# A change to a kernel

A Trainium2 kernel in Tile for eight cores. Each change is traced through the code before it is run; then its result is given, and at the end why.

## The inputs

From the reference program:

~~~python
D_MODEL = 2048
BATCH = 1
SEQ = 256
DEPTH = 1
HEAD_DIM = 128
SB_HEADS = 6
SB_BLOCK = 128
DIL_GROUPS = ((128, 1), (512, 4), (2048, 16))
DIL_HEADS_PER_GROUP = 2
DIL_HEADS = DIL_HEADS_PER_GROUP * len(DIL_GROUPS)
GLA_HEADS = 4
GLA_DK = 128
GLA_DV = 256
GLA_GATE_RANK = 16
GLA_GATE_TAU = 16.0
GLA_CHUNK = 64
N_BRANCH = 3
D_FF = -(-8 * D_MODEL // (3 * 256)) * 256
N_MOD = 6
EPS = 1e-6
SB_W = SB_HEADS * HEAD_DIM
DIL_W = DIL_HEADS * HEAD_DIM
DIL_OUT_W = DIL_HEADS_PER_GROUP * HEAD_DIM
GLA_QK_W = GLA_HEADS * GLA_DK
GLA_V_W = GLA_HEADS * GLA_DV
IN_SPLITS = (SB_W, SB_W, SB_W, DIL_W, DIL_W, DIL_W, GLA_QK_W, GLA_QK_W, GLA_V_W, GLA_V_W, GLA_GATE_RANK, N_BRANCH * D_MODEL)
IN_WIDTH = sum(IN_SPLITS)
kernel_name = "hybrid_sb_dilated_gla_adaln_block"
_drawn_inputs = setup_float32
def setup_float32(seed: int = 0) -> dict:
    key = jax.random.key(0)
    ks = jax.random.split(key, 20)
    L, D = DEPTH, D_MODEL
    def normal(k, shape, scale):
        return jax.random.normal(k, shape, jnp.float32) * scale
    return {
        "x": normal(ks[0], (BATCH, SEQ, D), 1.0),
        "c": normal(ks[1], (BATCH, D), 1.0),
        "w_ada": normal(ks[2], (L, D, N_MOD * D), 0.5 * D ** -0.5),
        "b_ada": normal(ks[3], (L, N_MOD * D), 0.02),
        "norm1_gain": 1.0 + normal(ks[4], (L, D), 0.02),
        "norm2_gain": 1.0 + normal(ks[5], (L, D), 0.02),
        "w_in": normal(ks[6], (L, D, IN_WIDTH), D ** -0.5),
        "sb_q_gain": 1.0 + normal(ks[7], (L, HEAD_DIM), 0.02),
        "sb_k_gain": 1.0 + normal(ks[8], (L, HEAD_DIM), 0.02),
        "dil_q_gain": 1.0 + normal(ks[9], (L, HEAD_DIM), 0.02),
        "dil_k_gain": 1.0 + normal(ks[10], (L, HEAD_DIM), 0.02),
        "w_gla_a": normal(ks[11], (L, GLA_GATE_RANK, GLA_QK_W), GLA_GATE_RANK ** -0.5),
        "b_gla_a": normal(ks[12], (L, GLA_QK_W), 0.02),
        "gla_out_gain": 1.0 + normal(ks[13], (L, GLA_DV), 0.02),
        "w_br_sb": normal(ks[14], (L, SB_W, D), SB_W ** -0.5),
        "w_br_dil": normal(ks[15], (L, DIL_OUT_W, D), DIL_OUT_W ** -0.5),
        "w_br_gla": normal(ks[16], (L, GLA_V_W, D), GLA_V_W ** -0.5),
        "w_out": normal(ks[17], (L, D, D), D ** -0.5),
        "w_ffn_in": normal(ks[18], (L, D, 2 * D_FF), D ** -0.5),
        "w_ffn_out": normal(ks[19], (L, D_FF, D), D_FF ** -0.5),
    }
def setup_float32(seed=0):
    import zlib
    import numpy as np
    out = dict(_drawn_inputs(seed))
    spreads = {}
    factors = {'norm1_gain': 8.0,
     'norm2_gain': 8.0,
     'sb_q_gain': 28.673,
     'sb_k_gain': 30.827,
     'dil_q_gain': 8.0,
     'dil_k_gain': 8.0,
     'w_gla_a': 2.965,
     'b_gla_a': 41.957,
     'gla_out_gain': 8.0}
    for name, (base, spread) in spreads.items():
        noise = np.random.default_rng([zlib.crc32(name.encode()), seed]).standard_normal(out[name].shape)
        drawn = base * np.exp(spread * noise) if base else spread * noise
        out[name] = __import__('jax').numpy.asarray(drawn.astype(out[name].dtype))
    for name, factor in factors.items():
        out[name] = (out[name] * factor).astype(out[name].dtype)
    return out
def setup_inputs():
    return {k: jnp.asarray(v).astype(jnp.bfloat16) for k, v in setup_float32(0).items()}
~~~

## The kernel

This version passes the check below. Parts that the changes do not touch are left out, as marked.

~~~python
from contextlib import ExitStack
import concourse.bass as bass
from concourse import mybir
C8 = ("core_a", "core_b", "hbm")
AF = mybir.ActivationFunctionType
ALU = mybir.AluOpType
AX = mybir.AxisListType
bf = mybir.dt.bfloat16
f32 = mybir.dt.float32
i32 = mybir.dt.int32
EPS = 1e-6
G = [list(range(8))]
DF = 5632
DFC = 704
GATE0 = 7696
def input_shard_spec():
    return {
        "w_br_sb": (None, None, C8),
        "w_br_dil": (None, None, C8),
        "w_br_gla": (None, None, C8),
        "w_out": (None, None, C8),
        "w_ffn_out": (None, C8, None),
        "norm2_gain": (None, C8),
    }
def kernel(tc, ins, outs):
    nc = tc.nc
    out = outs[0]
    V, S, P, T, SP = nc.vector, nc.scalar, nc.gpsimd, nc.tensor, nc.sync
    x = ins["x"][0]
    w_ada = ins["w_ada"][0]
    w_in = ins["w_in"][0]
    w_fi = ins["w_ffn_in"][0]
    w_fo = ins["w_ffn_out"][0]
    with tc.sbuf_pool(name="w", bufs=1) as wp, tc.sbuf_pool(name="s", bufs=1) as sp, \
# ... lines 35 to 38 left out
        def ps():
            cnt[0] += 1
            if pps[0] is not None and cnt[0] % 2:
                return pps[0].tile([128, 512], f32, name="pb")
            return pp.tile([128, 512], f32, name="ps")
        cur = [sp]
        tps = []
        class _TP:
            def tile(self, *a, **k):
                return tps[-1].tile(*a, **k)
# ... lines 49 to 51 left out
        def st(shape, name, dt=f32):
            return cur[-1].tile(shape, dt, name=name)
        ada_t = [wp.tile([128, 16, 256], bf, name=f"ada{i}") for i in range(4)]
        AW = wp.tile([128, 16, 1152], bf, name="AW")
        GW = wp.tile([128, 3, 16, 256], bf, name="GW")
        BR = wp.tile([128, 16, 256], bf, name="BR")
        WO = wp.tile([128, 16, 256], bf, name="WO")
        FI = wp.tile([128, 16, 1408], bf, name="FI")
        hist = []
        depth = [0]
        def ld(o, i, after=None):
            d = SP.dma_start(out=o, in_=i)
            if after is not None:
                tc.add_manual_dep(d.ins, after.ins.name,
                                  mybir.DependencyInfo(mybir.DependencyClass.Sync, mybir.DependencyReason.DATA))
            hist.append(d.ins)
            if depth[0] and len(hist) > depth[0]:
                tc.add_manual_dep(d.ins, hist[-1 - depth[0]].name,
                                  mybir.DependencyInfo(mybir.DependencyClass.Sync, mybir.DependencyReason.DATA))
        def kp(ap):
            return ap.rearrange("(k p) n -> p k n", p=128)
        apos = [0]
        def al(shape, dt=f32):
            n = 1
            for d in shape[1:]:
                n *= d
            w = n * (2 if dt == f32 else 1)
            v = FI[:].rearrange("p k n -> p (k n)")[:, 18432 - apos[0] - w:18432 - apos[0]]
            apos[0] += w
            if dt == f32:
                v = v.bitcast(f32)
            if len(shape) == 3:
                v = v.rearrange("p (a b) -> p a b", a=shape[1])
            return v
        cw = xpool.tile([16, 128], bf, name="cw")
        n1w = xpool.tile([16, 128], bf, name="n1w")
        ba = xpool.tile([6, 256], bf, name="ba")
        gw = xpool.tile([5, 128], bf, name="gw")
        ng = xpool.tile([2, 256], bf, name="ng")
        x32 = xpool.tile([128, 512], bf, name="x32")
# ... lines 92 to 94 left out
        S.dma_start(out=cw[:], in_=ins["c"].rearrange("o (k p) -> (o k) p", p=128))
        S.dma_start(out=n1w[:], in_=ins["norm1_gain"].rearrange("o (k p) -> (o k) p", p=128))
        def ldx(e, q):
            e.dma_start(out=xn[:, :, q * 512:(q + 1) * 512],
                        in_=x[:, q * 512:(q + 1) * 512].rearrange("(b p) d -> p b d", p=128))
        S.preload_act_table_set("natural_log_exp_and_others")
        pid = SP.partition_id()
        def load_ada(t, j, parts=2, after=None):
            src = kp(w_ada[:, bass.ds(pid * 256 + j * 2048, 256)])
            n = 16 // parts
            for i in range(parts):
                ld(t[:, i * n:(i + 1) * n, :], src[:, i * n:(i + 1) * n, :], after)
        SP.dma_start(out=x32[:], in_=x[bass.ds(pid * 32, 32), :].rearrange("t (q f) -> (t q) f", q=4))
        SP.dma_start(out=ba[:], in_=ins["b_ada"].rearrange("o (j n) -> (o j) n", j=6)[:, bass.ds(pid * 256, 256)])
        load_ada(ada_t[0], 1)
        m_ss = st([128, 1], "m_ss")
        junk = xpool.tile([128, 512], bf, name="junk")
        i_ss = S.activation(junk[:], x32[:], AF.Square, accum_out=m_ss[:])
        load_ada(ada_t[1], 0, 2, i_ss)
        ldx(SP, 0)
        pid = nc.partition_id()
        hd = pid % 4
        role = (7 - pid) // 4 * 3 + pid // 6 + pid // 7
        ET = mybir.EngineType
        tc.switch_hint({e: role for e in (ET.PE, ET.Activation, ET.DVE, ET.Pool, ET.SP)}, 4, "role")
        def late_loads():
            for i, nm in enumerate(("sb_q_gain", "sb_k_gain", "dil_q_gain", "dil_k_gain")):
                SP.dma_start(out=gw[i:i + 1, :], in_=ins[nm][:, :])
            SP.dma_start(out=ng[0:1, :], in_=ins["norm2_gain"][:, :])
            SP.dma_start(out=ng[1:2, :], in_=ins["gla_out_gain"][:, :])
            SP.dma_start(out=gw[4:5, :], in_=ins["b_gla_a"][:, bass.ds(hd * 128, 128)])
            SP.dma_start(out=wga_b[:], in_=ins["w_gla_a"][0][:, bass.ds(hd * 128, 128)])
            SP.dma_start(out=xs[:], in_=x[:, bass.ds(pid * 256, 256)].rearrange("(b p) d -> p b d", p=128))
        ones_f = st([128, 256], "ones_f")
        V.memset(ones_f[:], 1.0)
# ... lines 130 to 134 left out
        P.affine_select(out=id_f[:], in_=ones_f[:, 0:128], pattern=[[-1, 128]], compare_op=ALU.is_equal,
                        fill=0.0, base=0, channel_multiplier=1)
# ... lines 137 to 139 left out
        P.affine_select(out=sel[:], in_=ones_f[:, 0:32], pattern=[[-4, 32]], compare_op=ALU.is_ge,
                        fill=0.0, base=0, channel_multiplier=1)
        P.affine_select(out=sel[:], in_=sel[:], pattern=[[4, 32]], compare_op=ALU.is_ge,
                        fill=0.0, base=3, channel_multiplier=-1)
        mo = [st([128, 3, 128], f"mo{h}", bf) for h in range(2)]
        for h in range(2):
            P.memset(mo[h][:], 0.0)
        def ptb():
            return ps()[:].bitcast(bf)
# ... lines 149 to 152 left out
        ce = st([128, 16], "ce")
        S.activation(ce[:], cT[:], AF.Exp, scale=-1.0)
        V.tensor_scalar_add(ce[:], ce[:], 1.0)
        V.reciprocal(ce[:], ce[:])
# ... lines 157 to 165 left out
        def ada_mm(t):
            p = ps()
            for m in range(2):
                for k in range(16):
                    T.matmul(p[:, m:m + 1], lhsT=t[:, k, m * 128:(m + 1) * 128], rhs=sc[:, k:k + 1],
                             start=k == 0, stop=k == 15)
            return p
        def bada(j):
            return baT[:, j, :]
        def exchange(name, dst, src, hold=None, **pat):
            if hold is not None:
                tc.hold_ready_signals(G, hold.ins, stream=name)
            with tc.collective(replica_groups=G, shared_outs=[dst], sems=1, stream=name) as cc:
                (recv,) = cc.sems
                inc = cc.remote_dma_broadcast_einops(dst, src, remote_sem=recv, **pat)
                cc.wait_inc(recv, inc, acquire=[dst])
            return cc.last_trigger
        def allgather(name, dst, src, hold=None):
            return exchange(name, dst, src, hold, repeat="R p f -> S p R f")
        def alltoall(name, dst, src, hold=None):
            return exchange(name, dst, src, hold, rearrange="R p S f -> S p R f")
        e_ss = st([128, 8, 1], "e_ss")
        allgather("ss", e_ss[:], m_ss[:])
        m_ada = st([128, 4], "m_ada")
        e_ada = st([128, 8, 4], "e_ada")
        pj = ada_mm(ada_t[0])
        V.tensor_tensor(m_ada[:, 2:4], pj[:, 0:2], bada(1), op=ALU.add)
        smat = xpool.tile([128, 8, 32], f32, name="smat")
        L1 = st([128, 258], "L1")
        invr = xpool.tile([128, 256], f32, name="invr")
# ... lines 196 to 207 left out
        for tb in range(2):
            T.matmul(pS[:, 256 + tb:257 + tb], lhsT=smf[:, tb * 128:(tb + 1) * 128], rhs=ones_f[:, 0:1],
                     start=True, stop=True)
        S.activation(L1[:], pS[:, 0:258], AF.Ln, scale=1.0 / 2048, bias=eps_t[:])
        S.activation(invr[:], L1[:, 0:256], AF.Exp, scale=0.5)
        S.activation(rstd[:], L1[:], AF.Exp, scale=-0.5)
        pj = ada_mm(ada_t[1])
        V.tensor_tensor(m_ada[:, 0:2], pj[:, 0:2], bada(0), op=ALU.add)
        V.tensor_copy(xn[:, 0, 512:514], m_ada[:, 0:2])
        allgather("ada", e_ada[:], m_ada[:])
        def front():
            V.scalar_tensor_tensor(a1[:].rearrange("p (r m) -> p r m", r=8), e_ada[:, :, 2:4], 1.0,
                                   vT[:, 0:16].rearrange("p (r m) -> p r m", r=8), op0=ALU.add, op1=ALU.mult)
            V.tensor_copy(sh1[:].rearrange("p (r m) -> p r m", r=8), e_ada[:, :, 0:2])
        def late_vecs(pv):
            gTw = tp.tile([5, 128], f32, name="gTw")
            V.tensor_copy(gTw[:], gw[:])
            ngw = tp.tile([2, 256], f32, name="ngw")
            V.tensor_copy(ngw[:], ng[:])
            T.transpose(pv[:, 0:5], gTw[:], id_f[0:5, 0:5])
            for m in range(2):
                T.transpose(pv[:, 6 + 2 * m:8 + 2 * m], ngw[:, m * 128:(m + 1) * 128], id_f[0:2, 0:2])
            V.tensor_copy(gT[:], pv[:, 0:5])
            V.tensor_copy(nT[:], pv[:, 6:10].rearrange("p (m w) -> p w m", m=2))
        h = st([128, 16, 256], "h", bf)
        pxs = [None] * 4
        def xtrans(q):
            for kk in range(4):
                k = q * 4 + kk
                for tb in range(2):
                    T.transpose(pxs[q][:, kk * 256 + tb * 128:kk * 256 + (tb + 1) * 128],
                                xn[:, tb, k * 128:(k + 1) * 128], id_b[:])
        def make_h(q):
            for kk in range(4):
                k = q * 4 + kk
                t = tp.tile([128, 256], f32, name="ht")
                S.activation(t[:], invr[:], AF.Copy, scale=sh1[:, k:k + 1])
                V.scalar_tensor_tensor(h[:, k, :], pxs[q][:, kk * 256:(kk + 1) * 256], a1[:, k:k + 1], t[:],
                                       op0=ALU.mult, op1=ALU.add)
        sg = st([128, 3, 2, 256], "sg")
        def load_gates(bs=(0, 1, 2)):
            for b in bs:
                src = kp(w_in[:, bass.ds(pid * 256 + GATE0 + b * 2048, 256)])
                for i in range(2):
                    SP.dma_start(out=GW[:, b, i * 8:(i + 1) * 8, :], in_=src[:, i * 8:(i + 1) * 8, :])
        def gate(b, m):
            p = ps()
            for k in range(16):
                T.matmul(p[:, 0:256], lhsT=GW[:, b, k, m * 128:(m + 1) * 128], rhs=h[:, k, :], start=k == 0, stop=k == 15)
            g = tp.tile([128, 256], f32, name="gt")
            gi = V.tensor_tensor(g[:], p[:, 0:256], nrstd[:], op=ALU.mult)
            V.tensor_scalar_min(g[:], g[:], 43.0)
            S.activation(g[:], g[:], AF.Exp)
            S.activation(g[:], g[:], AF.Ln, bias=1.0)
            S.activation(sg[:, b, m, :], g[:], AF.Exp, scale=-1.0)
            return gi
        def wave(cols, first=False):
            if first:
                xe = ExitStack()
                xtp = xe.enter_context(tc.psum_pool(name="xt", bufs=4))
                for q in range(4):
                    pxs[q] = xtp.tile([128, 1024], bf, name="xt")
                xtrans(0)
                front()
                make_h(0)
                V.tensor_scalar_mul(nrstd[:], rstd[:, 0:256], -1.0)
                V.scalar_tensor_tensor(erow[:], invr[:], EPS, invr[:], op0=ALU.mult, op1=ALU.mult)
            pl = [pp.tile([128, 512], f32, name="ps") for _ in cols]
            for k in range(16):
                if first and k % 4 == 2 and k < 12:
                    xtrans(k // 4 + 1)
                    make_h(k // 4 + 1)
                for p, (lo, w) in zip(pl, cols):
                    T.matmul(p[0:w, 0:256], lhsT=AW[:, k, lo:lo + w], rhs=h[:, k, :], start=k == 0, stop=k == 15)
            if first:
                late_vecs(xtp.tile([128, 1024], bf, name="xt")[:].bitcast(f32))
                xe.close()
            return pl
        def vnat(lo, w, dst):
            for tb in range(2):
                p = ps()
                for k in range(16):
                    T.matmul(p[:, 0:w], lhsT=h[:, k, tb * 128:(tb + 1) * 128], rhs=AW[:, k, lo:lo + w],
                             start=k == 0, stop=k == 15)
                S.activation(dst[:, tb, :], p[:, 0:w], AF.Copy, scale=rstd[:, 256 + tb:257 + tb])
        def load_cols(pieces, cuts, wx=False):
            for n, (lo, hi) in enumerate(zip(cuts[:-1], cuts[1:])):
                for dlo, src in pieces:
                    SP.dma_start(out=AW[:, lo:hi, dlo:dlo + src.shape[1]], in_=kp(src)[:, lo:hi, :])
                if wx and n < 3:
                    ldx(SP, n + 1)
            if wx:
                late_loads()
        def load_attn(c):
            load_cols([(0, c(0, 0, 384)), (384, c(768, 0, 128))], (0, 2, 6, 10, 16), True)
            load_cols([(512, c(768, 128, 256))], (0, 4, 8, 10, 12, 16))
            load_cols([(768, c(1536, 0, 384))], (0, 2, 4, 6, 8, 10, 12, 14, 16))
            load_gates()
        def qk_ss(p):
            sq = tp.tile([128, 256], bf, name="sq")
            S.activation(sq[:], p[:, 0:256], AF.Square)
            p2 = ps2()
            T.matmul(p2[:, 0:256], lhsT=ones_b[:], rhs=sq[:], start=True, stop=False)
            T.matmul(p2[:, 0:256], lhsT=ones_b[:], rhs=erow[:], start=False, stop=True)
            return p2
        def qk_fin(p, p2, gain, qh):
            r = tp.tile([128, 256], f32, name="qkr")
            S.activation(r[:], p2[:, 0:256], AF.Ln, scale=1.0 / 128)
            S.activation(r[:], r[:], AF.Exp, scale=-0.5)
            V.scalar_tensor_tensor(qh, p[:, 0:256], gain, r[:], op0=ALU.mult, op1=ALU.mult)
        def ps2():
            return pps[0].tile([128, 512], f32, name="pb")
        def common_qkv(gcol, mid=None, setup=None):
            qk = al([128, 6, 256])
            pl = wave([(i * 128, 128) for i in range(4)], first=True)
            if setup is not None:
                setup()
            gq = st([128, 2], "gq")
            V.tensor_scalar_mul(gq[:, 0:1], gT[:, gcol:gcol + 1], 128.0 ** -0.5)
            V.tensor_copy(gq[:, 1:2], gT[:, gcol + 1:gcol + 2])
            open_ps(arm_pb)
            vv = st([128, 2, 384], "vv", bf)
            p45 = []
            for i in range(4, 6):
                p = ps2()
                for k in range(16):
                    T.matmul(p[:, 0:256], lhsT=AW[:, k, i * 128:(i + 1) * 128], rhs=h[:, k, :], start=k == 0, stop=k == 15)
                p45.append(p)
                for n in (2 * i - 8, 2 * i - 7):
                    p2 = qk_ss(pl[n])
                    qk_fin(pl[n], p2, gq[:, 1:2] if n >= 3 else gq[:, 0:1], qk[:, n, :])
            pv_ = []
            if mid is not None:
                for tb in range(2):
                    p2 = qk_ss(p45[tb])
                    qk_fin(p45[tb], p2, gq[:, 1:2], qk[:, 4 + tb, :])
                mid(qk)
            for tb in range(2):
                p = pp.tile([128, 512], f32, name="ps")
                for k in range(16):
                    T.matmul(p[:, 0:384], lhsT=h[:, k, tb * 128:(tb + 1) * 128], rhs=AW[:, k, 768:1152],
                             start=k == 0, stop=k == 15)
                if mid is None:
                    p2 = qk_ss(p45[tb])
                    qk_fin(p45[tb], p2, gq[:, 1:2], qk[:, 4 + tb, :])
                S.activation(vv[:, tb, :], p[:, 0:384], AF.Copy, scale=rstd[:, 256 + tb:257 + tb])
            return qk, vv
        def arm_sb():
            i = pid % 2
            def c(base, lo, n):
                return w_in[:, bass.ds(i * 384 + (base + lo), n)]
            load_attn(c)
            mlt = st([128, 128], "mlt")
            P.affine_select(out=mlt[:], in_=ones_f[:, 0:128], pattern=[[1, 128]], compare_op=ALU.is_gt,
# ... lines 362 to 368 left out
            U = st([128, 128], "U", bf)
# ... lines 370 to 373 left out
            def f_z(hh):
# ... lines 375 to 378 left out
                az = tp.tile([128, 384], f32, name="az")
                S.activation(az[:], z[:, 0:384], AF.Abs)
                S.activation(az[:], az[:], AF.Exp, scale=-1.0)
                S.activation(az[:], az[:], AF.Ln, bias=1.0)
                sps = tp.tile([128, 384], f32, name="sps")
                V.scalar_tensor_tensor(sps[:], z[:, 0:384], 0.0, az[:], op0=ALU.max, op1=ALU.add)
                lr = tp.tile([128, 384], bf, name="lr")
                V.tensor_tensor(lr[:], sps[:], nm[:].rearrange("p a b -> p (a b)"), op=ALU.mult)
                lb = tp.tile([128, 384], f32, name="lb")
                V.tensor_tensor(lb[:], z[:, 0:384], sps[:], op=ALU.subtract)
                st8[hh] = [lr, lb]
            def f_a(hh):
# ... lines 391 to 397 left out
                w = tp.tile([128, 384], bf, name="wsb")
                S.activation(w[:], lb[:], AF.Exp)
                wm = w[:].rearrange("p (a b) -> p a b", a=3)[:, 0:3:2, :]
                V.tensor_tensor(wm, wm, mltb[:].unsqueeze(1).to_broadcast([128, 2, 128]), op=ALU.mult)
                st8[hh] = w
            def f_o(hh):
                w = st8[hh]
                o = ps()
                vs = [vv[:, tb, hh * 128:(hh + 1) * 128] for tb in range(2)]
                T.matmul(o[:, 0:128], lhsT=vs[0], rhs=w[:, 0:128], start=True, stop=True)
                T.matmul(o[:, 128:256], lhsT=vs[0], rhs=w[:, 128:256], start=True, stop=False)
                T.matmul(o[:, 128:256], lhsT=vs[1], rhs=w[:, 256:384], start=False, stop=True)
                V.tensor_copy(mo[0][:, hh, :], o[:, 0:128])
                V.tensor_copy(mo[1][:, hh, :], o[:, 128:256])
            f_z(0)
            f_z(1)
            f_z(2)
            gate(0, 0)
            f_a(0)
            f_a(1)
            gate(0, 1)
            f_o(0)
            f_a(2)
            f_o(1)
            gate(1, 0)
            f_o(2)
        def arm_dil(i):
            def c(base, lo, n):
                return w_in[:, base + i * 384 + lo:base + i * 384 + lo + n]
            load_attn(lambda b_, lo, n: c(2304 + b_, lo, n))
            heads = [3 * i + n for n in range(3)]
            bias = al([128, 3, 256])
            PT = st([128, 3, 384], "PT", bf)
            prs = []
            def setup():
                di = st([128, 256], "di", i32)
                P.iota(di[:], pattern=[[-1, 256]], base=128, channel_multiplier=1)
                df = st([128, 256], "df")
                V.tensor_copy(df[:], di[:])
                dm = st([128, 256], "dm", i32)
                dmf = st([128, 256], "dmf")
                for n, hd_ in enumerate(heads):
                    sl = 2.0 ** (-8.0 * (hd_ + 1) / 6.0)
                    g = hd_ // 2
                    if g == 0:
                        V.tensor_scalar(dmf[:], df[:], 128.5, -1e30, op0=ALU.is_gt, op1=ALU.mult)
                    else:
                        V.tensor_single_scalar(dm[:], di[:], 3 if g == 1 else 15, op=ALU.bitwise_and)
                        V.tensor_copy(dmf[:], dm[:])
                        V.tensor_scalar(dmf[:], dmf[:], 0.5, -1e30, op0=ALU.is_gt, op1=ALU.mult)
# ... lines 448 to 450 left out
            ORD = (0, 2, 1)
            pair = i
            def attn(qk):
# ... lines 454 to 456 left out
                for tb in range(2):
                    W = 128 + 128 * tb
# ... lines 459 to 464 left out
                    pr = st([128, 3, W], f"pr{tb}", bf)
                    for q, (lo, hi) in enumerate(((0, 2), (2, 3))):
                        v = lg[:, lo:hi, :].rearrange("p g s -> p (g s)")
                        j = pair if q == 0 else 1 - pair
                        V.reduce_max(nmx[:, tb, j:j + 1], v, axis=AX.X, negate=True)
                        S.activation(v, v, AF.Exp, bias=nmx[:, tb, j:j + 1], accum_out=sm[:, tb, j:j + 1])
                        V.reciprocal(rc[:, tb, j:j + 1], sm[:, tb, j:j + 1])
                        V.tensor_scalar_mul(pr[:, lo:hi, :], lg[:, lo:hi, :], rc[:, tb, j:j + 1])
                    prs.append(pr)
                ls = st([128, 2, 2], "ls")
                S.activation(ls[:], sm[:], AF.Ln)
                V.tensor_tensor(ls[:], ls[:], nmx[:], op=ALU.subtract)
                for tb in range(2):
                    V.tensor_copy(mo[tb][:, 2, 0:2], ls[:, tb, :])
                    V.tensor_tensor(mo[tb][:, 2, 2:4], ls[:, tb, :], mo[tb][:, 2, 0:2], op=ALU.subtract)
                gate(0, 0)
                gate(0, 1)
                gate(1, 0)
            qk, vv = common_qkv(2, attn, setup)
            for tb in range(2):
                pq = ps()[:].bitcast(bf)
                n = 0
                for g in range(3):
                    for sb in range(tb + 1):
                        T.transpose(pq[:, n * 128:(n + 1) * 128], prs[tb][:, g, sb * 128:(sb + 1) * 128], id_b[:])
                        n += 1
                if tb == 0:
                    V.tensor_copy(PT[:, :, 0:128], pq[:, 0:384].rearrange("p (g t) -> p g t", g=3))
                else:
                    V.tensor_copy(PT[:, :, 128:384], pq[:, 0:768].rearrange("p (g t) -> p g t", g=3))
            for q, ns in enumerate(((0, 1), (2,))):
                j = pair if q == 0 else 1 - pair
                o = ps()
                for n in ns:
# ... lines 499 to 503 left out
                    for sb in range(2):
                        T.matmul(o[:, 128:256], lhsT=vv[:, sb, g * 128:(g + 1) * 128],
                                 rhs=PT[:, n, 128 + sb * 128:256 + sb * 128],
                                 start=n == ns[0] and sb == 0, stop=n == ns[-1] and sb == 1)
                for hf in range(2):
                    V.tensor_copy(mo[hf][:, j, :], o[:, hf * 128:hf * 128 + 128])
        def arm_gla():
            def c(base, n):
                return w_in[:, bass.ds(hd * n + base, n)]
            load_cols([(0, c(4608, 128)), (128, c(5120, 128)), (256, c(6656, 256))], (0, 2, 6, 10, 16), True)
            load_cols([(768, w_in[:, 7680:7696])], (0, 16))
            load_cols([(512, c(5632, 256))], (0, 2, 4, 6, 8, 10, 12, 14, 16))
            load_gates()
            LV = (64, 32, 16, 8)
            lq = {b: al([128, 256], bf) for b in LV}
            lk = {b: al([128, 256], bf) for b in LV}
            for b in LV:
                P.memset(lq[b][:], 0.0)
                P.memset(lk[b][:], 0.0)
            it = st([128, 128], "it", i32)
            is_ = st([128, 128], "is", i32)
            P.iota(it[:], pattern=[[1, 128]], base=0, channel_multiplier=0)
            P.iota(is_[:], pattern=[[0, 128]], base=0, channel_multiplier=1)
            V.tensor_tensor(it[:], it[:], is_[:], op=ALU.bitwise_xor)
            xf = st([128, 128], "xf")
# ... lines 529 to 545 left out
            R = rstd[:, 0:256]
# ... lines 547 to 561 left out
            S.activation(ab[:], la[:], AF.Abs)
            S.activation(ab[:], ab[:], AF.Exp, scale=-1.0)
            S.activation(ab[:], ab[:], AF.Ln, bias=1.0)
            V.scalar_tensor_tensor(la[:], la[:], 0.0, ab[:], op0=ALU.min, op1=ALU.subtract)
            V.tensor_scalar_max(la[:], la[:], -160.0)
            cum = st([128, 256], "cum")
            V.tensor_tensor_scan(cum[:], ones_f[:], la[:], 0.0, op0=ALU.mult, op1=ALU.add)
            vv = st([128, 2, 256], "vvg", bf)
            vnat(512, 256, vv)
            sig = al([128, 2, 256])
            V.tensor_scalar(sig[:], rs[:], -1.0, 43.0, op0=ALU.mult, op1=ALU.min)
            S.activation(sig[:], sig[:], AF.Exp)
            S.activation(sig[:], sig[:], AF.Ln, bias=1.0)
            S.activation(sig[:], sig[:], AF.Exp, scale=-1.0)
            V.tensor_tensor(rs[:], rs[:], sig[:], op=ALU.mult)
            gate(0, 0)
            gate(0, 1)
            D = tp.tile([128, 256], f32, name="Dl")
            V.tensor_scalar(D[:], cum[:], cum[:, 127:128], None, op0=ALU.subtract)
            E = D
            S.activation(E[:, 0:128], D[:, 0:128], AF.Exp, scale=-1.0 / 16)
            S.activation(E[:, 128:256], D[:, 128:256], AF.Exp, scale=1.0 / 16)
            l128 = st([128, 256], "l128", bf)
            V.tensor_tensor(l128[:, 0:128], E[:, 0:128], ks[:, 0:128], op=ALU.mult)
            V.tensor_tensor(l128[:, 128:256], E[:, 128:256], qs[:, 128:256], op=ALU.mult)
            s128 = ps()
            T.matmul(s128[:, 0:128], lhsT=l128[:, 0:128], rhs=l128[:, 128:256], start=True, stop=True)
            Sx = st([128, 128], "Sx", bf)
            V.tensor_copy(Sx[:], s128[:, 0:128])
            cv = cum[:].rearrange("p (n b) -> p n b", b=8)
            D0 = tp.tile([128, 256], f32, name="Dl")
            V.tensor_tensor(D0[:].rearrange("p (n b) -> p n b", b=8), cv, cv[:, :, 3:4].to_broadcast([128, 32, 8]),
                            op=ALU.subtract)
            E0 = al([128, 2, 256])
            S.activation(E0[:, 0, :], D0[:], AF.Exp, scale=1.0 / 16)
            S.activation(E0[:, 1, :], D0[:], AF.Exp, scale=-1.0 / 16)
            q0 = st([128, 256], "q0", bf)
            k0 = st([128, 256], "k0", bf)
# ... lines 600 to 608 left out
            for b in LV:
                n = 128 // b
                cv = cum[:].rearrange("p (n b) -> p n b", b=2 * b)
                Dl = tp.tile([128, 256], f32, name="Dl")
                Dv = Dl[:].rearrange("p (n b) -> p n b", b=2 * b)
                V.tensor_tensor(Dv, cv, cv[:, :, b - 1:b].to_broadcast([128, n, 2 * b]), op=ALU.subtract)
                S.activation(Dv[:, :, 0:b], Dv[:, :, 0:b], AF.Exp, scale=-1.0 / 16)
                S.activation(Dv[:, :, b:2 * b], Dv[:, :, b:2 * b], AF.Exp, scale=1.0 / 16)
                def hv(t, o):
                    return t[:].rearrange("p (n b) -> p n b", b=2 * b)[:, :, o:o + b]
# ... lines 619 to 624 left out
                tl = tp.tile([128, 2, 128], bf, name="tl")
                V.tensor_tensor(tl[:], pb[:, 0:256].rearrange("p (a b) -> p a b", a=2),
                                mk[b][:].unsqueeze(1).to_broadcast([128, 2, 128]), op=ALU.mult)
                P.tensor_tensor(Sd[:], Sd[:], tl[:], op=ALU.add)
            gate(1, 0)
            o = ps()
            for m in range(2):
# ... lines 632 to 640 left out
            ro = st([128, 256], "ro")
            S.activation(ro[:], ss[:, 0:256], AF.Ln, scale=1.0 / 256, bias=eps_t[:])
            S.activation(ro[:], ro[:], AF.Exp, scale=-0.5)
            for m in range(2):
                V.tensor_tensor(rs[:, m, :], rs[:, m, :], ro[:], op=ALU.mult)
                for hf in range(2):
                    V.scalar_tensor_tensor(mo[hf][:, m, :], o[:, m * 256 + hf * 128:m * 256 + hf * 128 + 128],
                                           nT[:, 1, m:m + 1], rs[:, m, hf * 128:(hf + 1) * 128],
                                           op0=ALU.mult, op1=ALU.mult)
        arm_pb = [None]
        def open_ps(a_):
            pps[0] = a_[0].enter_context(tc.psum_pool(name="pb", bufs=4))
        for arm in tc.Switch(role, 4, hint="role"):
            with tc.sbuf_pool(name=f"arm{arm}", bufs=1) as ap_, \
# ... lines 655 to 657 left out
                arm_pb[0] = ae
                pps[0] = None
                apos[0] = 0
                if arm == 3:
                    arm_gla()
                elif arm == 0:
                    arm_sb()
                else:
                    arm_dil(arm - 1)
                cur.pop()
# ... lines 668 to 674 left out
        for i in range(2):
            ld(BR[:, 8 + i * 4:12 + i * 4, :], kp(ins["w_br_gla"][0])[:, i * 4:i * 4 + 4, :])
        load_ada(ada_t[2], 2, 4)
        for i in range(4):
            ld(WO[:, i * 4:(i + 1) * 4, :], kp(ins["w_out"][0])[:, i * 4:(i + 1) * 4, :])
        load_ada(ada_t[3], 4, 4)
        load_ada(ada_t[0], 3, 4)
        gsrc = kp(w_fi[:, bass.ds(pid * DFC, DFC)])
        usrc = kp(w_fi[:, bass.ds(pid * DFC + DF, DFC)])
        FO = AW[:].rearrange("p k n -> p (k n)")[:, 0:12288].rearrange("p (c n) -> p c n", c=6)
        def load_fi(c, after):
            lo, w, g0, u0 = ((0, 256, 0, 640), (256, 384, 256, 896), (640, 64, 1280, 1344))[c]
            if c == 2:
                ld(FI[:, :, g0:g0 + w], gsrc[:, :, lo:lo + w], after)
                ld(FI[:, :, u0:u0 + w], usrc[:, :, lo:lo + w], after)
                return
            for src, o in ((gsrc, g0), (usrc, u0)):
                for i in range(4):
                    ks_ = slice(i * 4, i * 4 + 4)
                    ld(FI[:, ks_, o:o + w], src[:, ks_, lo:lo + w], after)
        def load_fo():
            for c in range(5):
                ld(FO[:, c, :], w_fo[c * 128:(c + 1) * 128, :])
            ld(FO[0:64, 5, :], w_fo[640:704, :])
        def fi_blk(k, ci):
            return FI[:, k, ci * 128:ci * 128 + 128]
        post = es.enter_context(tc.sbuf_pool(name="post", bufs=1))
        cur.append(post)
        tps.append(es.enter_context(tc.sbuf_pool(name="tpost", bufs=2)))
        pps[0] = es.enter_context(tc.psum_pool(name="pbx", bufs=4))
        AWf = AW[:].rearrange("p k n -> p (k n)")
        GWf = GW[:].rearrange("p b k n -> p (b k n)")
        def gv(i):
            return GWf[:, i * 2048:(i + 1) * 2048].rearrange("p (r f) -> p r f", r=8)
        eo = [v.rearrange("p (r a t) -> p r a t", r=8, a=3)
              for v in (ada_t[1][:].rearrange("p k n -> p (k n)")[:, 0:3072], AWf[:, 12288:15360])]
        ey = [h[:].rearrange("p k t -> p (k t)")[:, hf * 2048:(hf + 1) * 2048].rearrange("p (r a t) -> p r a t", r=8, a=2)
              for hf in range(2)]
        ex = [t[:].rearrange("p k n -> p (k n)")[:, 0:2112].rearrange("p (r a t) -> p r a t", r=8, a=2)
              for t in (BR, ada_t[2])]
        my = [st([128, 2, 128], f"my{hf}", bf) for hf in range(2)]
        mx1 = [st([128, 2, 132], f"mx{hf}", bf) for hf in range(2)]
        x1 = st([128, 2, 256], "x1")
        for hf in range(2):
            P.memset(mx1[hf][:], 0.0)
        def fl(t):
            return t[:].rearrange("p a b -> p (a b)")
        def fl4(t):
            return t[:].rearrange("p r a b -> p r (a b)")
        for hf in range(2):
            tr_o = allgather(f"o{hf}", eo[hf].rearrange("p r a t -> p r (a t)"), fl(mo[hf]))
        P.memset(FO[64:128, 5, :], 0.0)
        gi = gate(1, 1)
        gate(2, 0)
        gate(2, 1)
        load_fi(0, None)
        px = ps()[:].bitcast(bf)
        for m in range(2):
            for tb in range(2):
                T.transpose(px[:, m * 256 + tb * 128:m * 256 + (tb + 1) * 128], xs[:, tb, m * 128:(m + 1) * 128], id_b[:])
        xT = st([128, 2, 256], "xT", bf)
        V.tensor_copy(xT[:], px[:, 0:512].rearrange("p (m t) -> p m t", m=2))
        def proj(rhs):
            p = ps()
            for m in range(2):
                for n, (kb, r) in enumerate(rhs):
                    T.matmul(p[:, m * 128:(m + 1) * 128], lhsT=BR[:, kb, m * 128:(m + 1) * 128], rhs=r,
                             start=n == 0, stop=n == len(rhs) - 1)
            return p
        for hf in range(2):
            tsl = slice(hf * 128, hf * 128 + 128)
            prod = []
            def gated(b, p):
                t = tp.tile([128, 2, 128], f32, name=f"yb{b}")
                V.tensor_tensor(t[:], p[:, 0:256].rearrange("p (m t) -> p m t", m=2), sg[:, b, :, tsl], op=ALU.mult)
                prod.append(t)
            oa, ob = (eo[hf][:, 6 + i, 0:2, :] for i in range(2))
            la4, lb4 = (eo[hf][:, 6 + i, 2, 0:4] for i in range(2))
            d4 = tp.tile([128, 4], f32, name="d4")
            V.tensor_tensor(d4[:], lb4, la4, op=ALU.subtract)
            d2 = tp.tile([128, 2], f32, name="d2")
            V.tensor_tensor(d2[:], d4[:, 0:2], d4[:, 2:4], op=ALU.add)
            V.tensor_scalar_min(d2[:], d2[:], 43.0)
            S.activation(d2[:], d2[:], AF.Exp)
            V.tensor_scalar_add(d2[:], d2[:], 1.0)
            V.reciprocal(d2[:], d2[:])
            dw = tp.tile([128, 2, 128], bf, name="dw")
            for j in range(2):
                V.tensor_scalar_mul(dw[:, j, :], id_b[:], d2[:, j:j + 1])
            od = tp.tile([128, 2, 128], bf, name="od")
            V.tensor_tensor(od[:], oa, ob, op=ALU.subtract)
            p0 = proj([(i, eo[hf][:, 4 + i // 3, i % 3, :]) for i in range(6)])
            pw = ps()
            T.matmul(pw[:, 0:256], lhsT=ones_b[:], rhs=dw[:].rearrange("p j t -> p (j t)"), start=True, stop=True)
            mix = tp.tile([128, 2, 128], bf, name="mix")
            V.tensor_tensor(mix[:], pw[:, 0:256].rearrange("p (j t) -> p j t", j=2), od[:], op=ALU.mult)
            V.tensor_tensor(mix[:], mix[:], ob, op=ALU.add)
            gated(0, p0)
            p2 = proj([(8 + i, eo[hf][:, i // 2, i % 2, :]) for i in range(8)])
            gated(2, p2)
            gated(1, proj([(6 + j, mix[:, j, :]) for j in range(2)]))
# ... lines 776 to 778 left out
        g1 = st([128, 2], "g1")
        pj = ada_mm(ada_t[2])
        V.tensor_tensor(g1[:], pj[:, 0:2], bada(2), op=ALU.add)
        s2 = st([128, 2], "s2")
        pj = ada_mm(ada_t[3])
        V.tensor_tensor(s2[:], pj[:, 0:2], bada(4), op=ALU.add)
        a2 = st([128, 2], "a2")
        V.scalar_tensor_tensor(a2[:], s2[:], 1.0, nT[:, 0, :], op0=ALU.add, op1=ALU.mult)
        pj = ada_mm(ada_t[0])
        for hf in range(2):
            V.tensor_tensor(mx1[hf][:, :, 128:129].rearrange("p m o -> p (m o)"), pj[:, 0:2], bada(3), op=ALU.add)
        sqx = []
        for hf in range(2):
            tsl = slice(hf * 128, hf * 128 + 128)
            p = ps()
            for m in range(2):
# ... lines 795 to 797 left out
            sq = tp.tile([128, 2, 128], bf, name="sqx")
            for m in range(2):
                V.scalar_tensor_tensor(x1[:, m, tsl], p[:, m * 128:(m + 1) * 128], g1[:, m:m + 1], xT[:, m, tsl],
                                       op0=ALU.mult, op1=ALU.add)
            S.activation(sq[:], x1[:, :, tsl], AF.Square)
            for m in range(2):
                S.activation(mx1[hf][:, m, 0:128], x1[:, m, tsl], AF.Copy, scale=a2[:, m:m + 1])
            sqx.append(sq)
        for hf in range(2):
            p2 = ps()
            for m in range(2):
                T.matmul(p2[:, 0:1], lhsT=sqx[hf][:, m, :], rhs=ones_b[:, 0:1], start=m == 0, stop=m == 1)
            V.tensor_copy(mx1[hf][:, 0, 130:131], p2[:, 0:1])
            xi = V.tensor_tensor(mx1[hf][:, 0, 131:132], p2[:, 0:1], mx1[hf][:, 0, 130:131], op=ALU.subtract)
            tr_x = allgather(f"x{hf}", ex[hf].rearrange("p r a t -> p r (a t)"), fl(mx1[hf]), tr_y)
            if hf == 0:
                load_fi(1, xi)
                load_fi(2, xi)
                load_ada(ada_t[1], 5, 4, xi)
                load_fo()
        x1n = st([128, 2, 256], "x1n")
        for hf in range(2):
            p = ps()
            for m in range(2):
                T.transpose(p[:, m * 128:(m + 1) * 128], x1[:, m, hf * 128:hf * 128 + 128], id_f[:])
            V.tensor_copy(x1n[:, hf, :], p[:, 0:256])
        bsb = st([128, 11], "bsb")
        act = [st([128, 6, 128], f"act{hf}", bf) for hf in range(2)]
        mp = [gv(hf) for hf in range(2)]
        ep = [gv(2 + hf) for hf in range(2)]
        mf = [st([128, 256], f"mf{hf}", bf) for hf in range(2)]
        ef = [gv(4 + hf) for hf in range(2)]
        ub = st([128, 1], "ub")
        for hf in range(2):
            P.memset(act[hf][:], 0.0)
        r2 = [st([128, 128], f"r2{hf}") for hf in range(2)]
        def stats2(hf):
            tot = st([128, 1], f"tot{hf}")
            V.reduce_sum(tot[:], ex[hf][:, :, 0, 130:132], axis=AX.XY)
            dg = tp.tile([128, 128], f32, name="dg")
            V.tensor_scalar_mul(dg[:], id_f[:], tot[:])
            p = ps()
            T.matmul(p[:, 0:128], lhsT=ones_f[:, 0:128], rhs=dg[:], start=True, stop=True)
            S.activation(r2[hf][:], p[:, 0:128], AF.Ln, scale=1.0 / 2048, bias=eps_t[:])
            S.activation(r2[hf][:], r2[hf][:], AF.Exp, scale=-0.5)
        def blk_mm(hf, ci):
            p = ps()
            N = 129 if hf == 0 else 128
            for k in range(16):
                T.matmul(p[:, 0:N], lhsT=fi_blk(k, ci), rhs=ex[hf][:, k // 2, k % 2, 0:N], start=k == 0, stop=k == 15)
            return p
        def blk_ev(hf, ci, p):
            if hf == 0:
                V.tensor_copy(bsb[:, ci:ci + 1], p[:, 128:129])
            t = tp.tile([128, 128], f32, name="ft")
            V.tensor_tensor(t[:], p[:, 0:128], r2[hf][:], op=ALU.mult)
            return t
        def ffn_group(hf, cis, first=False):
            for ci in cis:
                pg_ = blk_mm(hf, ci)
                pu_ = blk_mm(hf, 5 + ci)
                if first:
                    stats2(hf)
                    first = False
                tg = blk_ev(hf, ci, pg_)
                tu = blk_ev(hf, 5 + ci, pu_)
                S.activation(tg[:], tg[:], AF.Silu, bias=bsb[:, ci:ci + 1])
                V.scalar_tensor_tensor(act[hf][:, ci, :], tu[:], bsb[:, 5 + ci:6 + ci], tg[:], op0=ALU.add, op1=ALU.mult)
        def ffn_tail(hf):
            tt = blk_ev(hf, 10, blk_mm(hf, 10))
            if hf == 0:
                V.tensor_copy(ub[0:64, :], bsb[64:128, 10:11])
            tu = tp.tile([64, 128], f32, name="ftu")
            V.tensor_copy(tu[:], tt[64:128, :])
            S.activation(tt[0:64, :], tt[0:64, :], AF.Silu, bias=bsb[0:64, 10:11])
            V.scalar_tensor_tensor(act[hf][0:64, 5, :], tu[:], ub[0:64, :], tt[0:64, :], op0=ALU.add, op1=ALU.mult)
# ... lines 874 to 880 left out
        ffn_tail(1)
        pj = ada_mm(ada_t[1])
        g2 = st([128, 2], "g2")
        V.tensor_tensor(g2[:], pj[:, 0:2], bada(5), op=ALU.add)
# ... lines 885 to 891 left out
        for hf in range(2):
            for n in range(4):
                p = ps()
                for c in range(6):
                    T.matmul(p[:, 0:512], lhsT=act[hf][:, c, :], rhs=FO[:, c, n * 512:(n + 1) * 512],
                             start=c == 0, stop=c == 5)
                dst = mp[hf][:, 2 * n:2 * n + 2, :].rearrange("p a b -> p (a b)")
                if n % 2 == 0:
                    V.tensor_copy(dst, p[:, 0:512])
                else:
                    S.copy(dst, p[:, 0:512])
            alltoall(f"p{hf}", ep[hf], mp[hf], tr_x)
        for hf in range(2):
# ... lines 905 to 907 left out
            t = tp.tile([128, 256], f32, name="fin")
# ... lines 909 to 913 left out
~~~

## The check

Each version is built for the chip and then run in the instruction-level simulator with its race detector on. The run must end, and the outputs must be finite and agree with the reference within bounds. A version can fail by a data race, a semaphore race, a deadlock, NaN or inf, wrong values, a read of memory that it has not written, or a refusal by the build. The simulator fills memory that was never written with NaN and refuses most reads of bytes that still belong to an earlier tile. Tile gives a tile its slot at its first write; tiles of one tag take their slots in the order in which the code first writes them, while other ready work may be reordered; a deadlock over slots is found when the kernel is built.

## Change 1, to the kernel above

~~~diff
--- before.py
+++ after.py
@@ -244,22 +244,35 @@
                 S.activation(t[:], invr[:], AF.Copy, scale=sh1[:, k:k + 1])
                 V.scalar_tensor_tensor(h[:, k, :], pxs[q][:, kk * 256:(kk + 1) * 256], a1[:, k:k + 1], t[:],
                                        op0=ALU.mult, op1=ALU.add)
-        sg = st([128, 3, 2, 256], "sg")
+        sg = st([128, 2, 2, 256], "sg")
+        sg0 = st([128, 2, 256], "sg0", bf)
+        P.memset(sg0[:], 0.0)
         def load_gates(bs=(0, 1, 2)):
             for b in bs:
                 src = kp(w_in[:, bass.ds(pid * 256 + GATE0 + b * 2048, 256)])
                 for i in range(2):
                     SP.dma_start(out=GW[:, b, i * 8:(i + 1) * 8, :], in_=src[:, i * 8:(i + 1) * 8, :])
-        def gate(b, m):
+        eo10 = [v.rearrange("p (r a t) -> p r a t", r=10, a=3)
+                for v in (ada_t[1][:].rearrange("p k n -> p (k n)")[:, 0:3840],
+                          AW[:].rearrange("p k n -> p (k n)")[:, 12288:16128])]
+        eo = [v[:, 0:8, :, :] for v in eo10]
+        def gate(b, m, w=None, dst=None):
             p = ps()
             for k in range(16):
-                T.matmul(p[:, 0:256], lhsT=GW[:, b, k, m * 128:(m + 1) * 128], rhs=h[:, k, :], start=k == 0, stop=k == 15)
+                T.matmul(p[:, 0:256], lhsT=GW[:, b, k, m * 128:(m + 1) * 128] if w is None else w(k),
+                         rhs=h[:, k, :], start=k == 0, stop=k == 15)
             g = tp.tile([128, 256], f32, name="gt")
             gi = V.tensor_tensor(g[:], p[:, 0:256], nrstd[:], op=ALU.mult)
             V.tensor_scalar_min(g[:], g[:], 43.0)
             S.activation(g[:], g[:], AF.Exp)
             S.activation(g[:], g[:], AF.Ln, bias=1.0)
-            S.activation(sg[:, b, m, :], g[:], AF.Exp, scale=-1.0)
+            if dst is not None:
+                for hf in range(2):
+                    S.activation(dst[hf], g[:, hf * 128:hf * 128 + 128], AF.Exp, scale=-1.0)
+            elif b == 0:
+                S.activation(sg0[:, m, :], g[:], AF.Exp, scale=-1.0)
+            else:
+                S.activation(sg[:, b - 1, m, :], g[:], AF.Exp, scale=-1.0)
             return gi
         def wave(cols, first=False):
             if first:
@@ -298,11 +311,11 @@
                     ldx(SP, n + 1)
             if wx:
                 late_loads()
-        def load_attn(c):
+        def load_attn(c, bs=(0, 1, 2)):
             load_cols([(0, c(0, 0, 384)), (384, c(768, 0, 128))], (0, 2, 6, 10, 16), True)
             load_cols([(512, c(768, 128, 256))], (0, 4, 8, 10, 12, 16))
             load_cols([(768, c(1536, 0, 384))], (0, 2, 4, 6, 8, 10, 12, 14, 16))
-            load_gates()
+            load_gates(bs)
         def qk_ss(p):
             sq = tp.tile([128, 256], bf, name="sq")
             S.activation(sq[:], p[:, 0:256], AF.Square)
@@ -424,7 +437,7 @@
         def arm_dil(i):
             def c(base, lo, n):
                 return w_in[:, base + i * 384 + lo:base + i * 384 + lo + n]
-            load_attn(lambda b_, lo, n: c(2304 + b_, lo, n))
+            load_attn(lambda b_, lo, n: c(2304 + b_, lo, n), (1, 2))
             heads = [3 * i + n for n in range(3)]
             bias = al([128, 3, 256])
             PT = st([128, 3, 384], "PT", bf)
@@ -477,10 +490,8 @@
                 for tb in range(2):
                     V.tensor_copy(mo[tb][:, 2, 0:2], ls[:, tb, :])
                     V.tensor_tensor(mo[tb][:, 2, 2:4], ls[:, tb, :], mo[tb][:, 2, 0:2], op=ALU.subtract)
-                gate(0, 0)
-                gate(0, 1)
-                gate(1, 0)
             qk, vv = common_qkv(2, attn, setup)
+            gate(1, 0)
             for tb in range(2):
                 pq = ps()[:].bitcast(bf)
                 n = 0
@@ -513,7 +524,9 @@
             load_cols([(0, c(4608, 128)), (128, c(5120, 128)), (256, c(6656, 256))], (0, 2, 6, 10, 16), True)
             load_cols([(768, w_in[:, 7680:7696])], (0, 16))
             load_cols([(512, c(5632, 256))], (0, 2, 4, 6, 8, 10, 12, 14, 16))
-            load_gates()
+            load_gates((0,))
+            load_cols([(896, w_in[:, bass.ds((hd + 2) % 4 * 128 + (GATE0 + 1536), 128)])], (0, 8, 16))
+            load_gates((1, 2))
             LV = (64, 32, 16, 8)
             lq = {b: al([128, 256], bf) for b in LV}
             lk = {b: al([128, 256], bf) for b in LV}
@@ -576,6 +589,7 @@
             V.tensor_tensor(rs[:], rs[:], sig[:], op=ALU.mult)
             gate(0, 0)
             gate(0, 1)
+            gate(0, 0, lambda k: AW[:, k, 896:1024], [mo[hf][:, 2, :] for hf in range(2)])
             D = tp.tile([128, 256], f32, name="Dl")
             V.tensor_scalar(D[:], cum[:], cum[:, 127:128], None, op0=ALU.subtract)
             E = D
@@ -706,8 +720,6 @@
         GWf = GW[:].rearrange("p b k n -> p (b k n)")
         def gv(i):
             return GWf[:, i * 2048:(i + 1) * 2048].rearrange("p (r f) -> p r f", r=8)
-        eo = [v.rearrange("p (r a t) -> p r a t", r=8, a=3)
-              for v in (ada_t[1][:].rearrange("p k n -> p (k n)")[:, 0:3072], AWf[:, 12288:15360])]
         ey = [h[:].rearrange("p k t -> p (k t)")[:, hf * 2048:(hf + 1) * 2048].rearrange("p (r a t) -> p r a t", r=8, a=2)
               for hf in range(2)]
         ex = [t[:].rearrange("p k n -> p (k n)")[:, 0:2112].rearrange("p (r a t) -> p r a t", r=8, a=2)
@@ -721,9 +733,11 @@
             return t[:].rearrange("p a b -> p (a b)")
         def fl4(t):
             return t[:].rearrange("p r a b -> p r (a b)")
+        gbase = (13 - pid) // 8 * 3 + (13 - pid) // 7
+        for hf in range(2):
+            V.tensor_copy(eo10[hf][:, 8:10, 2, :], sg0[:, :, hf * 128:hf * 128 + 128])
         for hf in range(2):
             tr_o = allgather(f"o{hf}", eo[hf].rearrange("p r a t -> p r (a t)"), fl(mo[hf]))
-        P.memset(FO[64:128, 5, :], 0.0)
         gi = gate(1, 1)
         gate(2, 0)
         gate(2, 1)
@@ -746,7 +760,12 @@
             prod = []
             def gated(b, p):
                 t = tp.tile([128, 2, 128], f32, name=f"yb{b}")
-                V.tensor_tensor(t[:], p[:, 0:256].rearrange("p (m t) -> p m t", m=2), sg[:, b, :, tsl], op=ALU.mult)
+                if b:
+                    g = sg[:, b - 1, :, tsl]
+                else:
+                    g = eo10[hf].rearrange("p (f r) a t -> p f r a t", r=2)[:, bass.ds(gbase, 1), :, 2, :]
+                    g = g.rearrange("p f r t -> p (f r) t")
+                V.tensor_tensor(t[:], p[:, 0:256].rearrange("p (m t) -> p m t", m=2), g, op=ALU.mult)
                 prod.append(t)
             oa, ob = (eo[hf][:, 6 + i, 0:2, :] for i in range(2))
             la4, lb4 = (eo[hf][:, 6 + i, 2, 0:4] for i in range(2))
@@ -815,6 +834,7 @@
                 load_fi(2, xi)
                 load_ada(ada_t[1], 5, 4, xi)
                 load_fo()
+        P.memset(FO[64:128, 5, :], 0.0)
         x1n = st([128, 2, 256], "x1n")
         for hf in range(2):
             p = ps()
~~~

### Trace

1. The hunks, in order.
   - `sg` shrinks to `[128, 2, 2, 256]` f32. New `sg0` is `[128, 2, 256]` bf16, zeroed by Pool.
   - `eo10` views 10 rows of 3x128 in `ada_t[1]` 0:3840 and in AW 12288:16128; `eo` becomes its rows 0:8. `gate` gains `w` and `dst`.
   - `load_attn` takes `bs`. `arm_dil` loads only gates 1 and 2, drops `gate(0, 0)` and `gate(0, 1)`, and moves `gate(1, 0)` after `common_qkv`.
   - `arm_gla` loads 128 more columns into AW 896:1024 and runs a third branch-0 gate into `mo[hf][:, 2, :]`.
   - After the arms: `gbase`, two copies of `sg0` into `eo10` rows 8 and 9, and a register-offset read in `gated`. The memset of `FO[64:128, 5, :]` moves after `load_fo()`.

2. Roles from `role = (7 - pid) // 4 * 3 + pid // 6 + pid // 7`: pid 0 to 3 give 3 (gla), 4 and 5 give 0 (sb), 6 gives 1, 7 gives 2 (both dil). So cores 6 and 7 no longer compute their branch-0 gates, whose columns are GATE0+1536..1791 and GATE0+1792..2047.

3. Do the gla cores compute exactly these? The offset is `(hd + 2) % 4 * 128 + (GATE0 + 1536)`.
   - hd 0: 256, core 7 m=0. hd 1: 384, core 7 m=1.
   - hd 2: 0, core 6 m=0. hd 3: 128, core 6 m=1.
   
   The last column is 7696+1536+384+127 = 9743, inside the width 13840. `h` and `nrstd` cover all 256 tokens on every core, since `e_ss` and `e_ada` are gathered and x is loaded whole. The four blocks match.

4. Which rows does each core read? `gbase = (13 - pid) // 8 * 3 + (13 - pid) // 7`.
   - pid 0: 3+1 = 4, rows 8 and 9. pid 5: 8//8*3 + 8//7 = 4.
   - pid 6: 0+1 = 1, rows 2 and 3, from gla cores 2 and 3.
   - pid 7: 6//8 and 6//7 are 0, rows 0 and 1, from cores 0 and 1.
   
   These agree with step 3, in m order. The interval of the expression is 0 to 4, so `bass.ds(gbase, 1)` stays inside the 5 groups.

5. Is plane 2 of `mo` free on gla cores? The printed final loop writes `mo[hf][:, m, :]` for m 0 and 1 only. Plane 2 otherwise holds the start memset, which Tile orders before the two new activations. `fl(mo[hf])` then sends all 384 elements, and the gather places sender r in `eo` row r. On dil cores plane 2 still carries `ls`, in rows 6 and 7, which `la4` and `lb4` read; no gate read touches those rows.

6. Are the views legal? 10*3*128 = 3840, under the 4096 elements of `ada_t[1]`; 12288+3840 = 16128, under AW's 18432. FO ends at 12288. Row slice 0:8 keeps the old bytes, 0:3072 and 12288:15360, at the same addresses on all cores, and merging `(a t)` is contiguous. The self copy writes elements 3328:3456 and 3712:3840, outside the gather's destination. In the `gated` read, f steps 768 and r steps 384 with count 2, so `(f r)` merges exactly and the result is `[128, 2, 128]`.

7. Could the self copy overwrite data in use? AW's arm readers and `ada_mm(ada_t[1])` come earlier in code on the same tiles, so Tile derives those waits. Next writer of rows 8 and 9 in `ada_t[1]` is `load_ada(ada_t[1], 5, 4, xi)`, which follows the `gated` reads and also waits on `xi`, a later Vector instruction. Nothing printed rewrites AW above 15360 afterwards. Closed by that `xi` argument and the tracked access.

8. Does the register-offset read wait for remote bytes? `cc.wait_inc(recv, inc, acquire=[dst])` is the event that owns `eo`'s bytes. The same half's `d4` subtraction on Vector already reads `eo[hf]` before `gated(0, p0)`. Rows 8 and 9 come from a Vector copy; the Trainium skill warns that same-engine read-after-write needs a semaphore, and Tile's tracked dependency supplies it.

9. Operands: in0 is fp32 PSUM and in1 bf16 SBUF, so there is one PSUM tensor input. Registers on Vector already evaluate `role` with `// 6`, `// 7` and `7 - pid`, so the new arithmetic has the same forms. The skill page on PSUM describes register-held offsets for Vector operands. New activations write SBUF. Pool touches only `sg0` and FO, both SBUF.

10. Is any gate read unwritten? sb and gla write both halves of `sg0`, and dil copies the memset zeros, which its `gbase` never selects. `sg[:, b - 1]` with b 1 and 2 gets (1,0) in each arm, and (1,1), (2,0), (2,1) afterwards. On dil, `GW[:, 0]` stays unloaded; `gate(0, ...)` is no longer called there, and `gv(0)`, `gv(1)` are written by the FFN copies before `alltoall` sends them.

11. AW 896:1024 in gla: the other pieces end at 512, 768 and 784, so there is no overlap. Cuts (0, 8, 16) write all 16 k before the third gate reads them. Partly hidden `arm_gla` lines stay unjudged; the other printed loads fill no column past 784.

12. Slots: `cnt` falls by 2 in each dil arm and rises by 1 in gla, a net -3, so the alternation after the arms flips between `ps` and `pb`. Could a held tile block? `gate` frees its tile at the first Vector multiply. Post code holds two or three at once (`pg_`, `pu_`, the `stats2` tile), spread over both tags, and each reader follows its writer in code. In dil, `gate(1, 0)` now comes after the v tiles, which the `vv` activation drains. No circular hold appears in the printed lines. SBUF falls: `sg` loses 2048 bytes and `sg0` adds 1024.

13. The moved memset: `load_fo()` writes `FO[0:64, 5, :]`, the memset partitions 64 to 127, so neither overwrites the other. The readers are matmuls later in code, which depend on it. In code it follows both x-gathers.

14. Precision: the branch-0 gate is rounded to bf16, a relative error of at most about 2^-8, on a factor in 0 to 1. That is small beside existing rounding.

15. Forecast: the version should pass. The riskiest new access is the `bass.ds(gbase, 1)` read of `eo10`; the gather's `acquire=[dst]` and the values 4, 1, 0 of `gbase` close it. Residual risk lies in how the builder treats the register offset and in the hidden gla lines.

Verdict before the run: it passes the check (chance of passing: 80 in 100).

### Result

The version passed the check.

## Why change 1 passed

A near version read memory that it had not written, or went out of bounds:

~~~text
concourse.bass_interp.WorkerFailure: Worker process crashed during simulation: 7 (exit code 1), 8 (exit code 1)
Worker 7 raised RuntimeError: Attempt to read data for sbuf tensor sg0_402 (id: 52) accessed memory that's uninitialized
(The other workers' errors are in this exception's `raised`, and on stderr.)
~~~

From that version to this one:

~~~diff
--- before.py
+++ after.py
@@ -247,4 +247,5 @@
         sg = st([128, 2, 2, 256], "sg")
         sg0 = st([128, 2, 256], "sg0", bf)
+        P.memset(sg0[:], 0.0)
         def load_gates(bs=(0, 1, 2)):
             for b in bs:
~~~

The easiest place to break is `sg0` on the two dil cores. `load_attn(..., (1, 2))` and the removed `gate(0, 0)` and `gate(0, 1)` leave no gate that writes `sg0` there. Yet every core runs, after the arms, `V.tensor_copy(eo10[hf][:, 8:10, 2, :], sg0[:, :, hf * 128:hf * 128 + 128])`. `P.memset(sg0[:], 0.0)` gives that copy written bytes.

The near version lacks only that line. Its message says `sbuf tensor sg0_402` was read while uninitialized; workers 7 and 8 failed, which fits pids 6 and 7 if workers count from 1. The first read is likely the `hf` 0 copy. The rule comes from the stated check: a read of unwritten memory, like this Vector copy's, is refused, even when its value is later ignored.

The zeros reach no result. For pid 6 `gbase` is 1, so rows 2 and 3; for pid 7 it is 0, so rows 0 and 1. Those rows come from the gla cores' `mo[hf][:, 2, :]`, written by the third gate over AW 896:1024, and column offsets 256, 384, 0, 128 for hd 0 to 3 match. `cc.wait_inc(recv, inc, acquire=[dst])` makes later reads of the gathered rows wait for the count.

On a chip. No chip run of this version is shown, and a pass in the simulator leaves that open.

The trace in hindsight. The forecast was right. Step 10 decided it: "dil copies the memset zeros, which its `gbase` never selects" is exactly the line the near version lacks.
Step 12's "a net -3" holds: `cnt` is a Python counter that runs through all four arms of the `tc.Switch` loop while the kernel is built, so two dil arms at 2 fewer each and gla at 1 more give -3, and the alternation after the arms flips in the one program that every core runs.
Step 15 names the `gbase` read as riskiest, while the near run shows the `sg0` copy to be the fragile access.
Steps 5 and 11 rest partly on left-out gla lines. The pass settles, for the simulator, the register-offset and slot doubts.

To carry over. When a change drops a buffer's writer in some arms of a per-core switch, check every read after the join that all cores execute, even one whose value those cores discard.
